# A change to a kernel

A Trainium2 kernel in Tile. Each change is traced through the code before it is run; then its result is given, and at the end why.

## The inputs

From the reference program:

~~~python
D_MODEL = 1024
BATCH = 1
SEQ = 512
DEPTH = 2
CHUNK = 64
LEFT_CHUNKS = 8
BAND = LEFT_CHUNKS + 1
ATTN_HEAD_DIM = 64
ATTN_HEADS = D_MODEL // ATTN_HEAD_DIM
MAX_REL = 256
DN_HEAD_DIM = 128
DN_HEADS = D_MODEL // DN_HEAD_DIM
DN_WIDTH = DN_HEADS * DN_HEAD_DIM
CONV_K = 4
D_FF = 4 * D_MODEL
EPS = 1e-6
N_MIXERS = 2
N_ATTN_LAYERS = (DEPTH + 1) // 2
N_DN_LAYERS = DEPTH // 2
DEPTH_2 = 1
HEAD_DIM = 64
Q_BLOCK = 128
NORM_EPS = 1e-6
REL_BUCKETS = 32
REL_MAX_DIST = 2048
A_HEADS = 8
A_IDX_HEADS = 4
A_IDX_DIM = 64
A_TOPK_MAX = 256
B_HEADS = 8
B_KV_HEADS = 2
B_GROUP = B_HEADS // B_KV_HEADS
B_CMP_LEN = 32
B_CMP_STRIDE = 16
B_SEL_LEN = 64
B_SEL_TOPK_MAX = 16
B_WINDOW = 512
B_Q_BLOCK = 64
C_GROUPS = ((128, 1), (512, 4), (2048, 16))
C_HEADS_PER_GROUP = 4
C_HEADS = C_HEADS_PER_GROUP * len(C_GROUPS)
C_PAD = 2048
REL_HEADS = A_HEADS + B_HEADS + C_HEADS
D_FF_2 = ((8 * D_MODEL + 3 * 256 - 1) // (3 * 256)) * 256
IN_TOTAL = sum(IN_SIZES)
def setup_inputs(seed=0):
    out = dict(first_inputs(seed))
    for name, value in second_inputs(seed + 1).items():
        if name != "x":
            out[name + "_2"] = value
    return out
def setup_inputs(seed=0):
    import zlib
    import numpy as np
    out = dict(_drawn_inputs(seed))
    spreads = {}
    factors = {'attn_norm': 6.085,
     'attn_rel_bias': 3.071,
     'dn_norm': 18.388,
     'dn_head_norm': 29.528,
     'mlp_norm': 8.0,
     'qk_norm_g_2': 3.003}
    for name, (base, spread) in spreads.items():
        noise = np.random.default_rng([zlib.crc32(name.encode()), seed]).standard_normal(out[name].shape)
        drawn = base * np.exp(spread * noise) if base else spread * noise
        out[name] = jnp.asarray(drawn.astype(out[name].dtype))
    for name, factor in factors.items():
        out[name] = (out[name] * factor).astype(out[name].dtype)
    return out
~~~

## The kernel

This version passes the check below. Parts that the changes do not touch are left out, as marked.

~~~python
import numpy as np
import concourse.bass as bass
import concourse.bacc as bacc
import concourse.tile as tile
from concourse import mybir
from concourse.bass_utils import run_bass_kernel_spmd
F32 = mybir.dt.float32
F32R = mybir.dt.float32r
AF = mybir.ActivationFunctionType
ALU = mybir.AluOpType
PSUM = bass.MemoryType.PSUM
P = 128
T = 512
KD = 8
NEG = -1e30
class Flow:
    LAT = {"PE": 190.0, "DVE": 140.0, "ACT": 150.0, "POOL": 200.0, "DMA": 2000.0}
    def __init__(self):
        self.th = []
        self.done = set()
        self.eng = dict.fromkeys(self.LAT, 0.0)
# ... lines 22 to 25 left out
    def note(self, e, cost, outs, ins):
        t = self.eng[e]
        for x in ins:
            r = self.ready.get(x)
            if r is not None:
                t = max(t, r[0] if r[1] != e else r[0] - self.LAT[e])
        for x in outs:
            u = self.used.get(x)
            if u is not None and u[1] != e:
                t = max(t, u[0])
        t += cost
        self.eng[e] = t
        for x in outs:
            self.ready[x] = (t + self.LAT[e], e)
        for x in list(ins) + list(outs):
            u = self.used.get(x)
            if u is None or u[0] < t + 60.0:
# ... lines 43 to 45 left out
    def add(self, gen, prio=0):
        self.th.append([prio, len(self.th), gen, None, ()])
        self.th.sort(key=lambda h: (h[0], h[1]))
    def step(self, h):
# ... lines 50 to 55 left out
        if isinstance(r, str):
            h[3] = r
        elif r is not None:
            h[4] = [x if isinstance(x, str) else x.tensor.name for x in r]
    def when(self, h):
        t = 0.0
        for x in h[4]:
            if x[0] == "@":
                t = max(t, self.eng[x[1:]] - 1500.0)
            elif x[0] == "#":
                n = int(x[2:] or 1)
                r = self.ring.get(x[1], ())
                if len(r) + n > self.bufs[x[1]]:
                    t = max(t, sorted(self.free(y) for y in r)[n - 1 - self.bufs[x[1]] + len(r)])
            elif x in self.ready:
                t = max(t, self.ready[x][0])
        return t
    def run(self):
        while self.th:
            ok = [h for h in self.th if h[3] is None or h[3] in self.done]
            assert ok, [h[3] for h in self.th]
            now = self.eng["PE"] + 30.0
            for h in ok:
                if self.when(h) <= now:
                    break
# ... lines 81 to 83 left out
class Eng:
    def __init__(self, flow, e, name):
        self._f, self._e, self._n = flow, e, name
    def __getattr__(self, op):
        fn = getattr(self._e, op)
        def call(*a, **k):
            ap = lambda x: hasattr(x, "tensor") and hasattr(x, "free_size")
            out = a[0] if a else k["out"]
            ins = [x for x in list(a[1:]) + [v for n, v in k.items() if n not in ("out", "accum_out")] if ap(x)]
# ... lines 93 to 97 left out
            if self._n == "PE":
# ... lines 99 to 101 left out
                elif ins[0].dtype == F32R:
# ... lines 103 to 106 left out
                if tp is not None and f.col is not None and tp[1] != f.col:
                    c, f.col = 20.0, None
                else:
                    f.col = None if tp is None else tp[1]
# ... lines 111 to 130 left out
class Chip:
    def __init__(self, flow, nc):
        self.tensor = Eng(flow, nc.tensor, "PE")
        self.vector = Eng(flow, nc.vector, "DVE")
        self.scalar = Eng(flow, nc.scalar, "ACT")
        self.gpsimd = Eng(flow, nc.gpsimd, "POOL")
        self.sync = Eng(flow, nc.sync, "DMA")
class Kern:
    def __init__(self, tc, I, O):
        self.tc, self.I, self.O = tc, I, O
        self.flow = Flow()
        self.nc = Chip(self.flow, tc.nc)
# ... lines 143 to 149 stand in the diff
        return self.sb.tile([parts, cols], dt, name=f"t{self.n}", tag=tag, bufs=self.bufs[tag])
    def pt(self, tag, cols=T):
        self.n += 1
        t = self.ps.tile([P, cols], F32, name=f"p{self.n}", tag=tag, bufs=self.pbufs[tag])
        ring = self.ring.setdefault(tag, [])
        f = self.flow
        if len(ring) == self.pbufs[tag]:
            old = min(ring, key=f.free)
            ring.remove(old)
            f.used[t.tensor.name] = f.used.get(old, (0.0, None))
        ring.append(t.tensor.name)
        return t
    def split(self, src, w=T, tag=None, n=1):
        hi = self.tl(w, F32R, tag=tag)
        lo = self.tl(w, F32R, tag=tag)
        for i in range(n):
            c = slice(i * w // n, (i + 1) * w // n)
            self.nc.scalar.copy(hi[:, c], src[:, c])
            self.nc.vector.tensor_tensor(lo[:, c], src[:, c], hi.bitcast(F32)[:, c], ALU.subtract)
        return hi, lo
    def w_plan(self, chunks):
        self.wq = chunks
        self.wdma = self.wsplit = 0
        self.wraw, self.wt = {}, {}
    def w_dma(self, upto):
        while self.wdma < min(upto, len(self.wq)):
            src, w = self.wq[self.wdma]
            r = self.tl(w, tag="wr")
            n = 2 if self.wdma == 0 else 1
            for i in range(n):
                c = slice(i * w // n, (i + 1) * w // n)
                self.nc.sync.dma_start(r[:, c], src[:, c])
            self.wraw[self.wdma] = r
            self.wdma += 1
    def w_need(self, i, old=None):
        old = i if old is None else old
        self.w_dma(old + self.bufs["wh"] // 2 + 3)
        while self.wsplit < min(old + self.bufs["wh"] // 2, len(self.wq)):
            j = self.wsplit
            self.w_dma(j + 1)
            self.wt[j] = self.split(self.wraw.pop(j), self.wq[j][1], tag="wh", n=2 if j == 0 else 1)
            self.wsplit += 1
        return self.wt[i]
    def mm3(self, ps, a, b, first, last):
        mm = self.nc.tensor.matmul
        mm(ps, a[0], b[0], start=first, stop=False)
        mm(ps, a[0], b[1], start=False, stop=False)
        mm(ps, a[1], b[0], start=False, stop=last)
    def dense(self, base, ntile, h, evac, lead=2, keys=None):
        nk = len(h)
        def one(ps, j, k, old):
            if j == 0 and keys and k in keys:
                yield keys[k]
            f = j * nk + k
            wh, wl = self.w_need(base + f // 8, base + old // 8)
            yield [wh, wl, *h[k]]
            c = (f % 8) * P
            self.mm3(ps, (wh[:, c:c + P], wl[:, c:c + P]), h[k], k == 0, k == nk - 1)
        j = 0
        while j < ntile:
            g = min(lead, ntile) if j == 0 else 1
            pss = []
            for jj in range(j, j + g):
                ps = self.pt("d")
                pss.append(ps)
                for k in range(nk - (1 if g > 1 else 0)):
                    yield from one(ps, jj, k, jj * nk + k if g == 1 else j * nk)
            for jj in range(j, j + g):
                if g > 1:
                    yield from one(pss[jj - j], jj, nk - 1, jj * nk + nk - 1)
# ... lines 220 to 226 left out
    def sq_add(self, s, x, scale=1.0):
        sq = self.tl()
        self.nc.scalar.activation(sq, x, AF.Square, scale=scale)
        if s is not None:
            self.nc.vector.tensor_tensor(sq, sq, s, ALU.add)
        return sq
    def rstd(self, ss=None, ones=None):
        ps = self.pt("t")
        self.nc.tensor.matmul(ps, self.ones_m if ones is None else ones,
                              self.ss if ss is None else ss, start=True, stop=True)
        r = self.tl(tag="r")
        self.nc.scalar.activation(r, ps, AF.Ln, bias=self.eps)
        self.nc.scalar.activation(r, r, AF.Exp, scale=-0.5)
        return r
    def rcols(self, r):
        ps = self.pt("t")
        for i in range(4):
            self.nc.tensor.matmul(ps[:, i:i + 1], r[:, i * P:(i + 1) * P], self.ident[:, 0:1],
                                  start=True, stop=True)
        c = self.cs.tile([P, 4], F32, name=f"rc{self.n}", tag="rc", bufs=2)
        self.nc.vector.tensor_copy(c, ps[:, 0:4])
        return c
    def prep(self, x, w):
        hi, lo = self.tl(dt=F32R), self.tl(dt=F32R)
        self.nc.scalar.activation(hi, x, AF.Copy, scale=w)
        self.nc.vector.scalar_tensor_tensor(lo, x, w, hi.bitcast(F32), ALU.mult, ALU.subtract)
        return hi, lo
    def setup(self, ctx, wq):
        tc, nc = self.tc, self.nc
        self.bufs = dict(t=70, h=18, wr=3, wh=6, r=3, S=3)
        self.pbufs = self.flow.bufs = dict(d=3, s=2, t=2, m=1)
        self.sb = ctx.enter_context(tc.tile_pool(name="sb", bufs=1))
        self.cs = ctx.enter_context(tc.tile_pool(name="cs", bufs=1))
        self.dr = ctx.enter_context(tc.tile_pool(name="dr", bufs=1, space=bass.MemoryType.DRAM))
        self.ps = ctx.enter_context(tc.tile_pool(name="ps", bufs=1, space=PSUM))
        ctx.enter_context(tc.manual_schedule())
        self.w_plan(wq)
        cv = self.I["cvec"]
        self.cv = self.cs.tile([P, cv.shape[1]], F32, name="cv")
        nc.sync.dma_start(self.cv, cv)
        self.x = []
        for k in range(KD):
            x = self.tl()
            nc.sync.dma_start(x, self.I["xT"][k])
            self.x.append(x)
            if k == 0:
                self.w_dma(1)
        self.w_dma(3)
        self.ident = self.cs.tile([P, P], F32, name="ident")
        nc.gpsimd.memset(self.ident, 1.0)
        nc.gpsimd.affine_select(self.ident, self.ident, pattern=[[1, P]], compare_op=ALU.is_equal,
                                fill=0.0, base=0, channel_multiplier=-1)
        self.ones_m = self.cs.tile([P, P], F32, name="ones_m")
        nc.vector.memset(self.ones_m, 1.0 / 1024)
        self.eps = self.cs.tile([P, 1], F32, name="eps")
        nc.vector.memset(self.eps, 1e-6)
        v = lambda n, i, w: self.cv[:, CV[n] + i:CV[n] + i + w]
# ... lines 284 to 286 left out
    def vec(self, name, i=0):
        o = CV[name] + i
        return self.cv[:, o:o + 1]
    def attn1_items(self, q, k, v, ot):
# ... lines 291 to 293 left out
        def scores(pair, qt, g):
            w = (qt + 1) * P
            s = [self.pt("s"), self.pt("s")]
            for i, (x, y) in enumerate(((0, 0), (0, 1), (1, 0))):
                for a in range(2):
                    r = slice(a * 64, a * 64 + 64)
                    nc.tensor.matmul(s[a][:, :w], q[pair][x][r, qt * P:(qt + 1) * P],
                                     k[pair][y][r, :w], start=(i == 0), stop=(i == 2))
            pr = []
            nm = self.cs.tile([P, 4], F32, name=f"nm{self.n}", tag="nm", bufs=6)
            for a in range(2):
# ... lines 305 to 308 left out
                pr.append(sb)
            for a in range(2):
                nc.scalar.activation(pr[a][:, :w], pr[a][:, :w], AF.Exp, bias=nm[:, a:a + 1],
                                     scale=-1.0, accum_out=nm[:, 2 + a:3 + a])
            nc.vector.reciprocal(nm[:, 0:2], nm[:, 2:4])
            for a in range(2):
                nc.vector.tensor_scalar(pr[a][:, :w], pr[a][:, :w], nm[:, a:a + 1], None, op0=ALU.mult)
            return pr
        def trans(pair, qt, pr):
            w = (qt + 1) * P
            pts = []
# ... lines 320 to 343 left out
        todo, todo2 = [], []
        def tail(keep):
            if len(todo) > keep:
                it = todo.pop(0)
                yield it[2] + ["#t2"]
                todo2.append(it[:2] + (trans(*it),))
            if len(todo2) > keep or (todo2 and not todo):
                it = todo2.pop(0)
                yield it[2]
                pv(*it)
# ... lines 354 to 359 left out
        for pair in range(8):
# ... lines 361 to 370 left out
    def attn1(self):
# ... lines 372 to 381 left out
        q, kk, v, ot = {}, {}, [[None, None] for _ in range(4)], {}
        self.flow.add(self.attn1_items(q, kk, v, ot), 0)
        R = [None, None]
# ... lines 385 to 388 left out
            def f(j, ps):
                fin()
                t = self.tl()
                nc.vector.tensor_tensor(t, ps, R[0], ALU.mult)
                if scale == 1.0:
                    dst[key] = self.split(t)
                else:
                    hi, lo = self.tl(dt=F32R), self.tl(dt=F32R)
                    nc.scalar.activation(hi, t, AF.Copy, scale=scale)
                    nc.vector.scalar_tensor_tensor(lo, t, scale, hi.bitcast(F32), ALU.mult, ALU.subtract)
                    dst[key] = (hi, lo)
            return f
        base = 0
        for pair in range(8):
# ... lines 403 to 405 left out
            if pair % 2 == 0:
# ... lines 407 to 409 left out
                for tok in range(4):
                    ps = self.pt("d")
                    for k in range(KD):
                        wh, wl = self.w_need(base + k // 4, base)
# ... lines 414 to 433 left out
        yield from self.dense(base, 8, OT(), wo, lead=2, keys={i: f"o{i}" for i in range(8)})
# ... lines 435 to 438 left out
        base = self.wbase
# ... lines 440 to 489 left out
        pt = self.pt("t")
# ... lines 491 to 495 left out
        self.be = cs.tile([P, 4, 8], F32, name="be")
# ... lines 497 to 527 left out
    def dn_head(self, h, cv, gc):
# ... lines 529 to 634 left out
        py = self.pt("s")
# ... lines 636 to 664 left out
        S = None
        for c in range(4):
# ... lines 667 to 684 left out
            S = ns
# ... lines 686 to 688 left out
        oc = self.tl()
# ... lines 690 to 692 left out
        ps = self.pt("t")
        mm(ps, self.c_ones128, sq, start=True, stop=True)
        nc.scalar.activation(sq, ps, AF.Ln, bias=self.eps)
        nc.scalar.activation(sq, sq, AF.Exp, scale=-0.5)
        nc.vector.tensor_tensor(oc, oc, sq, ALU.mult)
        self.on[h] = oc
        self.flow.done.add(f"on{h}")
    def delta(self, nextvec):
        nc = self.nc
        h = self.h
        base = self.wbase
# ... lines 704 to 709 left out
        self.on = {}
# ... lines 711 to 714 left out
            nc.vector.tensor_tensor(y[0:40, :], ps[0:40, :], st["R"][0:40, :], ALU.mult)
# ... lines 716 to 718 left out
        cv = {}
        def conv(i):
            def f(j, ps):
                y, c = self.tl(), self.tl()
                nc.vector.tensor_tensor(y, ps, st["R"], ALU.mult)
                w = lambda t: self.vec("conv", t * 24 + i)
                nc.scalar.activation(c, y, AF.Copy, scale=w(3))
                for t in range(3):
                    s = 3 - t
                    nc.vector.scalar_tensor_tensor(c[:, s:], y[:, :T - s], w(t), c[:, s:], ALU.mult, ALU.add)
                cl.append(c)
# ... lines 730 to 743 left out
                nc.vector.tensor_tensor(t, ps, st["R"], ALU.mult)
# ... lines 745 to 759 left out
        yield from self.dense(base, 8, y, wo, lead=2)
# ... lines 761 to 766 left out
    def b2_norm(self):
# ... lines 768 to 771 left out
        ps = self.pt("t")
        nc.tensor.matmul(ps, self.ones_m, self.ssb, start=True, stop=True)
# ... lines 774 to 776 left out
        R = self.tl(tag="r")
        nc.scalar.activation(R, t, AF.Ln, bias=self.eps)
        nc.scalar.activation(R, R, AF.Exp, scale=-0.5)
        nc.vector.tensor_tensor(R, R, Rf, ALU.mult)
        self.R = R
        self.flow.done.add("R")
        self.xd = []
        for k in range(KD):
            yield [self.x[k], "@DVE"]
            nc.vector.scalar_tensor_tensor(self.x[k], self.x[k], self.vec("final_norm", k), Rf, ALU.mult, ALU.mult)
            self.xd.append(self.dr.tile([P, T], F32, name=f"xd{k}"))
# ... lines 788 to 794 left out
        ps = self.pt("t")
        nc.tensor.matmul(ps, self.c_blk, sq, start=True, stop=True)
        nc.scalar.activation(sq, ps, AF.Ln, bias=self.eps)
# ... lines 798 to 808 left out
    def scaled(self, ps, parts=slice(0, P)):
        t = self.tl()
        self.nc.vector.tensor_tensor(t[parts, :], ps[parts, :], self.R[parts, :], ALU.mult)
        return t
    def soft_scores(self, groups, qt, joint):
# ... lines 814 to 817 left out
        for gi, g in enumerate(groups):
# ... lines 819 to 827 left out
            pr = []
# ... lines 829 to 840 left out
        for gi, (pr, w) in enumerate(out):
# ... lines 842 to 845 left out
        if joint:
# ... lines 847 to 851 left out
        for gi, (pr, w) in enumerate(out):
            for a in range(2):
                c = a if joint else 2 * gi + a
                gate = groups[gi].get("gate")
                if gate is None:
                    nc.vector.tensor_scalar(pr[a][:, :w], pr[a][:, :w], nm[:, c:c + 1], None, op0=ALU.mult)
                else:
                    nc.vector.tensor_scalar(pr[a][:, :w], pr[a][:, :w], nm[:, c:c + 1], gate[a],
                                            op0=ALU.mult, op1=ALU.mult)
        return out
    def soft_trans(self, ps):
        nc = self.nc
        res = []
        for pr, w in ps:
            o = []
            for a in range(2):
                yield [pr[a], "#t"]
                t = self.pt("t")
                for kt in range(w // P):
                    nc.tensor.transpose(t[:, kt * P:(kt + 1) * P], pr[a][:, kt * P:(kt + 1) * P], self.ident)
                d = self.tl(w)
                if a == 0:
                    nc.scalar.copy(d[:, :w], t[:, :w])
                else:
                    nc.vector.tensor_copy(d[:, :w], t[:, :w])
                o.append(d)
            res.append(o)
        return res
    def soft_pv(self, o, groups, pts, qt, first=True):
        nc = self.nc
        mms = [(gi, g, kt) for gi, g in enumerate(groups) for kt in range(*g["kr"])]
        for i, (gi, g, kt) in enumerate(mms):
            c = (kt - g["kr"][0]) * P
            for a in range(2):
                nc.tensor.matmul(o[a * 64:a * 64 + 64, qt * P:(qt + 1) * P], g["v"](kt, a), pts[gi][a][:, c:c + P],
                                 start=(first and i == 0), stop=(i == len(mms) - 1), tile_position=(0, a * 64))
# ... lines 888 to 909 stand in the diff
                yield it
                continue
            pair, qt, groups, joint, pre = it
            pr = yield from self.soft_scores(groups, qt, joint)
            if prev:
                yield from tail(*prev)
            prev = (pair, qt, groups, pre, pr)
        yield from tail(*prev)
        self.flow.done.add(tag)
    def bias2(self, h, w=T):
        b = self.I["bias2"]
        t = self.tl(w)
        self.nc.sync.dma_start(t, b[h][:, T - w:])
        return t
    def dsa_index(self, qt, iq, ik, iw, masks):
        nc = self.nc
        yield "idx"
        yield "ik"
# ... lines 928 to 933 stand in the diff
                for a in range(2):
                    r = slice(a * 64, a * 64 + 64)
                    nc.tensor.matmul(s[a][:, :w], iq[p][x][r, qt * P:(qt + 1) * P], ik[y][r, :w],
                                     start=(i == 0), stop=(i == 2))
            for a in range(2):
                c = iw[:, qt, 2 * p + a:2 * p + a + 1]
                if p == 0 and a == 0:
                    nc.vector.tensor_scalar(acc[:, :w], s[a][:, :w], 0.0, c, op0=ALU.max, op1=ALU.mult)
                else:
                    t = self.tl()
                    nc.scalar.activation(t[:, :w], s[a][:, :w], AF.Relu)
                    nc.vector.scalar_tensor_tensor(acc[:, :w], t[:, :w], c, acc[:, :w], ALU.mult, ALU.add)
        d = slice(qt * P, w)
        nc.vector.tensor_tensor(acc[:, d], acc[:, d], self.c_tri, ALU.add)
        for i in range(16):
            yield [acc, "@DVE"]
            mx = self.cs.tile([P, 8], F32, name=f"mx{self.n}", tag="mx", bufs=6)
            self.n += 1
            nc.vector.max(out=mx, in_=acc[:, :w])
            nc.vector.match_replace(out=acc[:, :w], in_to_replace=mx, in_values=acc[:, :w], imm_value=-3e38)
        yield [acc, "@DVE"]
        nc.vector.tensor_scalar(acc[:, :w], acc[:, :w], -2e38, NEG, op0=ALU.is_gt, op1=ALU.mult)
        masks[qt] = acc
        self.flow.done.add(f"mask{qt}")
    def dsa_items(self, q, ak, av, masks):
        nc = self.nc
        yield "ak"
        for pair in range(4):
            yield f"aq{pair}"
            q[pair] = self.split(q[pair])
            gt = [self.bias2(2 * pair + a) for a in range(2)]
            for qt in range(4):
                w = (qt + 1) * P
                if qt:
                    yield f"mask{qt}"
                    bias = []
                    for a in range(2):
                        m = self.tl(w)
                        nc.gpsimd.tensor_tensor(m[:, :w], gt[a][:, T - w:], masks[qt][:, :w], ALU.add)
                        bias.append(m[:, :w])
                else:
                    bias = [g[:, T - w:] for g in gt]
                yield (pair, qt, [dict(q=q[pair], k=ak, kr=(0, qt + 1), bias=bias,
                                       v=lambda kt, a: av[:, kt, :])], False, None)
    def nsa_compress(self, kc, vc, kcmp, vz):
        nc = self.nc
        mm = nc.tensor.matmul
        yield "kcvc"
        pos = self.cs.tile([P, 32], F32, name="cpos")
        nc.sync.dma_start(pos, self.I["cmp_pos"])
        nc.gpsimd.memset(vz, 0.0)
        hi, lo = self.tl(32, F32R), self.tl(32, F32R)
        for i, src in ((0, kc), (1, vc)):
# ... lines 987 to 993 stand in the diff
                for g in range(2):
                    mv = src[g][:, 2 * lp:2 * lp + 16 * 30 + 1:16]
                    mm(ps[0:64, g * 32:g * 32 + 31], wl, mv, start=(lp == 0 and g == 0), stop=(lp == 15 and g == 1),
# ... lines 997 to 1009 left out
            if i == 0:
# ... lines 1011 to 1022 left out
                nc.scalar.copy(hi, f)
                nc.vector.tensor_tensor(lo, f, hi.bitcast(F32), ALU.subtract)
                kcmp += [hi, lo]
            else:
# ... lines 1027 to 1031 left out
                for qt in range(4):
                    nc.vector.tensor_copy(vz[qt * 32:qt * 32 + 32, qt * P:(qt + 1) * P], ps[0:32, 0:P])
        self.flow.done.add("cmp")
    def nsa_cmp_probs(self, q, kcmp, gate):
# ... lines 1036 to 1038 left out
        for qt in range(4):
# ... lines 1040 to 1044 left out
        sb = self.tl(256)
# ... lines 1046 to 1064 left out
        nc.scalar.copy(d, t[:, 0:256])
        return d
    def nsa_stream(self, q, kk, kcmp, vsw, vz, gates, ot):
        nc = self.nc
        gw = gates.rearrange("p t (h b) -> p t h b", b=3)
        box = {}
        def items():
            yield "kw"
            yield "vsw"
            yield "cmp"
            for pair in range(4):
                yield f"bq{pair}"
                q[pair] = self.split(q[pair])
                hd = (pair, pair + 4)
                gt = [self.bias2(8 + h) for h in hd]
                d = yield from self.nsa_cmp_probs(q[pair], kcmp, [gw[:, :, h, 0] for h in hd])
                def pre(o, qt, d=d):
                    for a in range(2):
                        nc.tensor.matmul(o[a * 64:a * 64 + 64, qt * P:(qt + 1) * P],
                                         vz[:, qt * P + a * 64:qt * P + a * 64 + 64], d[:, a * P:(a + 1) * P],
                                         start=True, stop=False, tile_position=(0, a * 64))
                for qt in range(4):
                    bias = [g[:, T - (qt + 1) * P:] for g in gt]
                    yield (pair, qt, [dict(q=q[pair], k=kk[b], kr=(0, qt + 1), bias=bias,
                                           gate=[gw[:, qt, h, 1 + b:2 + b] for h in hd],
                                           v=lambda kt, a, b=b: vsw[kt // 2][:, (kt % 2) * 256 + b * P + a * 64:
                                                                              (kt % 2) * 256 + b * P + a * 64 + 64])
# ... lines 1092 to 1097 stand in the diff
                q[g, pair], k[g, pair] = self.split(q[g, pair]), self.split(k[g, pair])
            gt = [[self.bias2(16 + g * 4 + 2 * pair + a, 256 if g == 0 else T) for a in range(2)] for g in range(3)]
            for qt in range(4):
                gs = []
                for g in range(3):
                    kr = (max(0, qt - 1), qt + 1) if g == 0 else (0, qt + 1)
                    w = (kr[1] - kr[0]) * P
                    gs.append(dict(q=q[g, pair], k=k[g, pair], kr=kr, bias=[x[:, (256 if g == 0 else T) - w:] for x in gt[g]],
                                   v=lambda kt, a, g=g, p=pair: v[g][kt // 2][:, (kt % 2) * 256 + p * P + a * 64:
                                                                               (kt % 2) * 256 + p * P + a * 64 + 64]))
                yield (pair, qt, gs, True, None)
    def nproj(self, base, h, dst, col, key):
        for tok in range(4):
            ps = self.pt("d")
            for k in range(KD):
                wh, wl = self.w_need(base + k // 4, base)
                yield [wh, wl]
                c = (k % 4) * 256
                ts = slice(tok * P, (tok + 1) * P)
                self.mm3(ps[:, :256], (h[k][0][:, ts], h[k][1][:, ts]), (wh[:, c:c + 256], wl[:, c:c + 256]),
                         k == 0, k == KD - 1)
            self.nc.scalar.activation(dst[tok // 2][:, (tok % 2) * 256:(tok % 2) * 256 + 256], ps[:, :256],
                                      AF.Copy, scale=col[:, tok:tok + 1])
        self.flow.done.add(key)
    def block2(self):
        nc, fl = self.nc, self.flow
        h = self.h
        base = self.wbase
        self.b2_consts()
        fl.add(self.b2_norm(), 1)
        ak, iq, ik, aq, oa = [], {}, [], {}, {}
        misc = {}
        av = self.tl(256)
        av3 = av.rearrange("p (t c) -> p t c", c=64)
        cs = self.cs
        gates = cs.tile([P, 4, 24], F32, name="gates")
        iw = cs.tile([P, 4, 4], F32, name="iw")
        def ak_task(t):
            yield [t]
            h1, l1 = self.tl(dt=F32R), self.tl(dt=F32R)
            lo, hi = slice(0, 64), slice(64, P)
            for a in (lo, hi):
                nc.scalar.copy(h1[a, :], t[hi, :])
            nc.vector.tensor_tensor(l1[hi, :], t[hi, :], h1.bitcast(F32)[hi, :], ALU.subtract)
            nc.scalar.copy(l1[lo, :], l1.bitcast(F32)[hi, :])
            ik.extend([h1, l1])
            fl.done.add("ik")
            yield from self.headnorm(t, 1)
            h2, l2 = self.tl(dt=F32R), self.tl(dt=F32R)
            for a in (lo, hi):
                nc.scalar.copy(h2[a, :], t[lo, :])
            nc.vector.tensor_tensor(l2[lo, :], t[lo, :], h2.bitcast(F32)[lo, :], ALU.subtract)
            nc.scalar.copy(l2[hi, :], l2.bitcast(F32)[lo, :])
            ak.extend([h2, l2])
            fl.done.add("ak")
        def misc_task(t):
            yield [t, "#t"]
            ps = self.pt("t")
            for r in range(4):
                nc.tensor.transpose(ps[:, r * P:(r + 1) * P], t[:, r * P:(r + 1) * P], self.ident)
            p3 = ps.rearrange("p (t c) -> p t c", c=P)
            nc.vector.tensor_copy(av3, p3[:, :, 0:64])
            nc.vector.tensor_copy(iw, p3[:, :, 88:92])
            nc.scalar.activation(gates, p3[:, :, 64:88], AF.Sigmoid)
            fl.done.add("idx")
# ... lines 1163 to 1185 stand in the diff
                    s = slice(g * 64, g * 64 + 64)
                    nc.vector.tensor_tensor(dst[g][0:64, :], ps[s, :], self.R[s, :], ALU.mult)
                    nc.vector.tensor_tensor(dst[g][64:128, 0:T - 1], ps[s, 1:], self.R[s, 1:], ALU.mult)
# ... lines 1189 to 1257 stand in the diff
        for k in range(KD):
            self.x.append(self.tl())
            nc.sync.dma_start(self.x[k], self.xd[k])
        def wo(j, ps):
            nx = self.x[j]
            nc.vector.tensor_tensor(nx, ps, nx, ALU.add)
            self.h.append(self.prep(nx, self.vec("norm2", j)))
            self.ss_add(nx)
        yield from self.dense(base, 8, acc, wo, lead=2)
        self.wbase = base + 8
    def ffn(self):
        nc = self.nc
        h, base = self.h, self.wbase
        R = None
        u = []
        sg = []
        def gu(j, ps):
            nonlocal R
            if R is None:
                R = self.rstd()
            if j % 2 == 0:
                t = self.tl()
                nc.vector.tensor_tensor(t, ps, R, ALU.mult)
                nc.scalar.activation(t, t, AF.Silu)
                sg.append(t)
            else:
                t = sg.pop()
                nc.vector.tensor_tensor(t, t, ps, ALU.mult)
                u.append(self.split(t))
        yield from self.dense(base, 44, h, gu, lead=2)
        base += 44
        def down(j, ps):
            t = self.tl()
            nc.vector.tensor_tensor(t, ps, R, ALU.mult)
# ... lines 1292 to 1297 stand in the diff
_o = 0
for _n, _w in CVEC:
    CV[_n] = _o
# ... lines 1301 to 1304 left out
def tmode(w):
    k, n = w.shape
    a = w.reshape(k // P, P, n // P, P).transpose(2, 0, 1, 3).reshape(-1, 8, P, P)
    return np.ascontiguousarray(a.transpose(0, 2, 1, 3).reshape(-1, P, 8 * P))
def nmode(w):
    k, n = w.shape
    a = w.reshape(2, 4, P, n // 256, 256).transpose(3, 0, 2, 1, 4)
    return np.ascontiguousarray(a.reshape(-1, P, 1024))
# ... lines 1313 to 1315 left out
def rows(v):
    o = np.zeros((P, 1), v.dtype)
    o[:len(v), 0] = v
    return o
def masks():
# ... lines 1321 to 1324 left out
    m = [np.where(k >= p, 0.0, NEG), np.where(k < p, 0.0, -NEG), np.zeros((P, 256)),
         (p == 127) & (k >= 0), f == l, (l % 2 == 1) & (f == l - 1),
         np.ones((P, P)), np.full((P, P), 1.0 / 128)]
    for b in (2, 4, 8, 16, 32):
        m.append(((l // b) % 2 == 0) & (f // b == l // b + 1))
    oh = np.zeros((2, 8, 4, P), np.float32)
    for h in range(8):
        oh[h // 4, h, h % 4] = 1.0
    return (np.ascontiguousarray(np.concatenate([a.astype(np.float32) for a in m], axis=1)),
            oh.reshape(2, 8, 4 * P))
def lay(a):
# ... lines 1336 to 1343 left out
    o["cmask"], o["coh"] = masks()
    w = g("dn_w_in")[0]
    wq, wk, wv, wz = (tmode(w[:, i * 1024:(i + 1) * 1024]) for i in range(4))
    ab = np.zeros((1024, P), w.dtype)
    ab[:, 0:8] = w[:, 4096:4104]
    ab[:, 32:40] = w[:, 4104:4112]
    parts = [tmode(ab)[0]]
    for h in range(8):
        parts += [wk[h], wq[h], wv[h]]
    parts += list(wz) + list(tmode(g("dn_w_o")[0]))
    o["w2"] = np.stack(parts)
# ... lines 1355 to 1358 left out
    wq, wk = tmode(w[:, :1024]), tmode(w[:, 1024:2048])
    wv = nmode(w[:, 2048:])
    parts = []
    for p in range(8):
        parts += [wq[p], wk[p]]
        if p % 2 == 0:
            parts += [wv[p], wv[p + 1]]
    parts += list(tmode(g("attn_w_o")[0]))
    o["w1"] = np.stack(parts)
    for i in range(2):
        up, dn = g("mlp_w_up")[i], g("mlp_w_down")[i]
        parts = []
        for hf in range(2):
            parts.append(tmode(up[:, hf * 2048:(hf + 1) * 2048]))
            parts.append(tmode(dn[hf * 2048:(hf + 1) * 2048]))
        o[f"wm{i}"] = np.concatenate(parts)
    lay2(o, g)
    return o
def lay2(o, g):
    w = g("w_in_2")[0]
    off = np.cumsum([0, 512, 64, 64, 256, 64, 4, 512, 768, 24, 2304, 3072])
    a_q, a_k, a_v, i_q, i_k, i_w, b_q, b_kv, b_g, c_qkv, mix = (w[:, off[i]:off[i + 1]] for i in range(11))
    kc, vc, ks, vs, kw, vw = (b_kv[:, i * P:(i + 1) * P] for i in range(6))
    cat = lambda *x: np.concatenate(x, axis=1)
# ... lines 1383 to 1401 stand in the diff
    o["w3"] = np.concatenate(parts)
    o["cmp_w"] = np.ascontiguousarray(
        g("nsa_cmp_w_2")[0].reshape(2, 16, 2, 64, 64).transpose(0, 2, 3, 1, 4).reshape(2, P, 1024))
# ... lines 1405 to 1422 left out
def wlist(I):
    q = []
    for n in ("w1", "wm0", "w2", "wm1", "w3"):
        if n not in I:
            continue
# ... lines 1428 to 1444 left out
def kernel(**inputs):
    ins = lay(inputs)
    nc = bacc.Bacc("TRN2", target_bir_lowering=False, num_devices=1)
    I = {n: nc.dram_tensor(n, a.shape, mybir.dt.from_np(a.dtype), kind="ExternalInput").ap() for n, a in ins.items()}
# ... lines 1449 to 1454 left out
~~~

## The check

Each version is built for the chip and then run in the instruction-level simulator with its race detector on. The run must end, and the outputs must be finite and agree with the reference within bounds. A version can fail by a data race, a semaphore race, a deadlock, NaN or inf, wrong values, a read of memory that it has not written, or a refusal by the build. The simulator fills memory that was never written with NaN and refuses most reads of bytes that still belong to an earlier tile. Tile gives a tile its slot at its first write; tiles of one tag take their slots in the order in which the code first writes them, while other ready work may be reordered; a deadlock over slots is found when the kernel is built. The race detector takes semaphore waits and drains, with what follows from them, as order. Queue order serves between TensorE's matmuls and transposes, except in the row-tile case below; on another engine it does not order a compute instruction's write after an earlier compute instruction's read, whatever the distance. It also counts as data races, when nothing orders them, two engines on one PSUM bank and 32-partition quadrant, reads included; two matmuls from different row tiles of one tiling mode into one bank and quadrant; and two Pool instructions in which different Q7 cores both read or both write the same 16 partitions, the cores being counted from each operand's start partition. A wait on an engine's compute instruction covers its earlier compute instructions. Most reads of SBUF or PSUM bytes last written under another tensor's name are refused, padding included.

## Change 1, to the kernel above

~~~diff
--- before.py
+++ after.py
@@ -143,7 +143,6 @@
         self.ring = self.flow.ring = {}
         self.n = 0
         self.cnt = {}
-        self.flow.done.add("mfree")
     def tl(self, cols=T, dt=F32, parts=P, tag=None):
         self.n += 1
         tag = tag or ("t" if cols > 256 else "h")
@@ -888,22 +887,19 @@
     def soft_stream(self, items, ot, tag):
         nc = self.nc
         prev = None
-        ob = {}
         def tail(pair, qt, groups, pre, pr):
             pts = yield from self.soft_trans(pr)
-            yield [p for o in pts for p in o]
+            yield [*(p for o in pts for p in o), "#m"]
+            o = self.pt("m")
             if qt == 0:
-                while "mfree" not in self.flow.done:
-                    yield "mfree"
-                self.flow.done.discard("mfree")
-                ob[pair] = self.pt("m")
+                ot[pair] = self.tl()
             if pre:
-                pre(ob[pair], qt)
-            self.soft_pv(ob[pair], groups, pts, qt, first=pre is None)
+                pre(o, qt)
+            self.soft_pv(o, groups, pts, qt, first=pre is None)
+            c = slice(qt * P, (qt + 1) * P)
+            nc.scalar.copy(ot[pair][:, c], o[:, c])
             if qt == 3:
-                ot[pair] = self.tl()
-                nc.scalar.copy(ot[pair], ob.pop(pair))
-                self.flow.done.add("mfree")
+                ot[pair] = self.split(ot[pair])
                 self.flow.done.add(f"{tag}{pair}")
         for it in items:
             if isinstance(it, (str, list)):
@@ -928,6 +924,7 @@
         w = (qt + 1) * P
         acc = self.tl()
         for p in range(2):
+            yield f"iq{p}"
             yield [*iq[p], *ik, "#s2"]
             s = [self.pt("s"), self.pt("s")]
             for i, (x, y) in enumerate(((0, 0), (0, 1), (1, 0))):
@@ -987,7 +984,7 @@
             w = [self.tl(), self.tl()]
             for j in range(2):
                 nc.sync.dma_start(w[j], self.I["cmp_w"][i, :, j * T:(j + 1) * T])
-            yield [w[1], *src, "#s"]
+            yield [w[1], *src, "#s2"]
             ps = self.pt("s")
             for lp in range(16):
                 wl = w[lp // 8][:, (lp % 8) * 64:(lp % 8) * 64 + 64]
@@ -1092,6 +1089,7 @@
                                       for b in range(2)], False, pre)
         yield from self.soft_stream(items(), ot, "ob")
     def dil_items(self, q, k, v):
+        yield "ob"
         for pair in range(2):
             yield f"cq{pair}"
             for g in range(3):
@@ -1163,23 +1161,15 @@
         masks = {}
         for qt in (3, 2, 1):
             fl.add(self.dsa_index(qt, iq, ik, iw, masks), 4)
-        pend = []
-        yield from self.dense(base, 2, h, lambda j, ps: pend.append(ps), lead=2)
-        yield "R"
-        self.rc = self.rcols(self.R)
-        fl.add(ak_task(self.scaled(pend[0])), 1)
-        iq[0] = self.split(self.scaled(pend[1]))
-        base += 2
-        yield from self.dense(base, 1, h, lambda j, ps: iq.__setitem__(1, self.split(self.scaled(ps))))
-        yield from self.dense(base + 1, 1, h, lambda j, ps: fl.add(misc_task(self.scaled(ps)), 1))
-        base += 2
         def qk(dst, key, gain, done, split=False):
             return lambda j, ps: fl.add(self.qk_task(self.scaled(ps), gain, dst, key, done, split), 1)
-        kc = [self.tl(), self.tl()]
-        vc = [self.tl(), self.tl()]
-        vz = self.tl()
+        kc, vc, vz = [self.tl(), self.tl()], [self.tl(), self.tl()], self.tl()
         vsw = [self.tl(), self.tl()]
+        cv = [[self.tl(), self.tl()] for _ in range(3)]
         kcmp, kk, bq, ob = [], {}, {}, {}
+        cq, ck, oc = {}, {}, {}
+        acc, mg = [], {}
+        pend = []
         def stack(dst, done):
             def f(j, ps):
                 for g in range(2):
@@ -1189,69 +1179,57 @@
                 if done:
                     fl.done.add(done)
             return f
-        fl.add(self.nsa_compress(kc, vc, kcmp, vz), 2)
-        fl.add(self.nsa_stream(bq, kk, kcmp, vsw, vz, gates, ob), 2)
-        yield from self.dense(base, 1, h, stack(kc, None))
-        yield from self.dense(base + 1, 1, h, stack(vc, "kcvc"))
-        del kc, vc
-        yield from self.dense(base + 2, 1, h, qk(kk, 0, 3, ("kw", 2), True))
-        yield from self.dense(base + 3, 1, h, qk(kk, 1, 3, ("kw", 2), True))
-        base += 4
-        yield from self.nproj(base, h, vsw, self.rc, "vsw")
-        base += 2
-        for i in range(4):
-            yield from self.dense(base, 1, h, qk(bq, i, 2, (f"bq{i}", 1)))
-            base += 1
-        for i in range(4):
-            yield from self.dense(base, 1, h, qk(aq, i, 0, (f"aq{i}", 1)))
-            base += 1
-        acc = []
-        mg = {}
         def mix(br):
-            nonlocal base
             mg[br] = []
             yield from self.dense(base, 8, h, lambda j, ps: mg[br].append(self.scaled(ps)), lead=1)
-            base += 8
-        def branch(br, o, nk, last=False):
-            nonlocal base
-            hk = [self.split(o.pop(i)) for i in range(nk)]
             for t in mg[br]:
                 nc.scalar.activation(t, t, AF.Sigmoid)
+        def branch(br):
+            o, nk, tag = ((oa, 4, "oa"), (ob, 4, "ob"), (oc, 2, "oc"))[br]
+            yield tag
             def y(j, ps):
                 t = mg[br][j]
                 nc.vector.tensor_tensor(t, t, ps, ALU.mult)
-                if br == 1:
+                if len(acc) < 8:
                     acc.append(t)
                 else:
                     nc.vector.tensor_tensor(acc[j], acc[j], t, ALU.add)
-                    if last:
+                    if br == 2:
                         acc[j] = self.split(acc[j])
                 mg[br][j] = None
-            yield from self.dense(base, 8, hk, y, lead=1)
-            base += nk
-        yield from mix(1)
-        yield from mix(0)
-        yield "ob"
-        fl.add(self.soft_stream(self.dsa_items(aq, ak, av3, masks), oa, "oa"), 2)
-        yield from branch(1, ob, 4)
-        cq, ck, oc = {}, {}, {}
-        cv = [[self.tl(), self.tl()] for _ in range(3)]
-        for g in range(3):
-            yield from self.nproj(base, h, cv[g], self.rc, f"cv{g}x")
-            base += 2
-        dil = self.soft_stream(self.dil_items(cq, ck, cv), oc, "oc")
-        for pair in range(2):
-            for g in range(3):
-                yield from self.dense(base, 1, h, qk(ck, (g, pair), 5, (f"cq{pair}", 6)))
-                yield from self.dense(base + 1, 1, h, qk(cq, (g, pair), 4, (f"cq{pair}", 6)))
-                base += 2
-            if pair == 0:
-                yield "oa"
-                fl.add(dil, 2)
-                yield from branch(0, oa, 4)
-        yield from mix(2)
-        yield "oc"
-        yield from branch(2, oc, 2, last=True)
+            yield from self.dense(base, 8, [o.pop(i) for i in range(nk)], y, lead=1)
+        one = lambda f: self.dense(base, 1, h, f)
+        def index_q(i):
+            def f(j, ps):
+                iq[i] = self.split(self.scaled(ps))
+                fl.done.add(f"iq{i}")
+            return f
+        part = {"iq": lambda i: one(index_q(i)),
+                "ai": lambda i: one(lambda j, ps: fl.add(ak_task(self.scaled(ps)), 1)),
+                "kc": lambda i: one(stack(kc, None)), "vc": lambda i: one(stack(vc, "kcvc")),
+                "kk": lambda i: one(qk(kk, i, 3, ("kw", 2), True)),
+                "vs": lambda i: self.nproj(base, h, vsw, self.rc, "vsw"),
+                "bq": lambda i: one(qk(bq, i, 2, (f"bq{i}", 1))),
+                "aq": lambda i: one(qk(aq, i, 0, (f"aq{i}", 1))),
+                "cv": lambda i: self.nproj(base, h, cv[i], self.rc, f"cv{i}x"),
+                "ck": lambda i: one(qk(ck, (i // 2, i % 2), 5, (f"cq{i % 2}", 6))),
+                "cq": lambda i: one(qk(cq, (i // 2, i % 2), 4, (f"cq{i % 2}", 6))),
+                "mg": mix, "ym": branch}
+        for qt in (3, 2, 1):
+            fl.add(self.dsa_index(qt, iq, ik, iw, masks), 4)
+        fl.add(self.nsa_compress(kc, vc, kcmp, vz), 2)
+        fl.add(self.nsa_stream(bq, kk, kcmp, vsw, vz, gates, ob), 2)
+        fl.add(self.soft_stream(self.dsa_items(aq, ak, av3, masks), oa, "oa"), 3)
+        fl.add(self.soft_stream(self.dil_items(cq, ck, cv), oc, "oc"), 3)
+        yield from self.dense(base, 2, h, lambda j, ps: pend.append(ps), lead=2)
+        yield "R"
+        self.rc = self.rcols(self.R)
+        fl.add(misc_task(self.scaled(pend[0])), 1)
+        qk(kk, 0, 3, ("kw", 2), True)(1, pend[1])
+        base += 2
+        for n, i in ORDER[2:]:
+            yield from part[n](i)
+            base += CHUNKS[n] if n != "ym" else (4, 4, 2)[i]
         self.ss_begin()
         self.h = []
         self.x = []
@@ -1292,6 +1270,12 @@
             nc.vector.tensor_tensor(t, t, self.x[j], ALU.add)
             nc.sync.dma_start(self.O["out"][j], t)
         yield from self.dense(base, 8, u, down, lead=1)
+ORDER = ([("mi", 0), ("kk", 0), ("kc", 0), ("vc", 0), ("kk", 1), ("vs", 0), ("bq", 0), ("ai", 0), ("bq", 1), ("iq", 0),
+          ("iq", 1), ("bq", 2), ("bq", 3), ("aq", 0), ("aq", 1), ("aq", 2), ("aq", 3), ("cv", 0), ("cv", 1), ("cv", 2),
+          ("ck", 0), ("cq", 0), ("ck", 2), ("cq", 2), ("ck", 4), ("cq", 4), ("mg", 1), ("ym", 1),
+          ("ck", 1), ("cq", 1), ("ck", 3), ("cq", 3), ("ck", 5), ("cq", 5), ("mg", 0), ("ym", 0), ("mg", 2), ("ym", 2)])
+CHUNKS = {n: 1 for n in ("mi", "kk", "kc", "vc", "bq", "ai", "iq", "aq", "ck", "cq")}
+CHUNKS.update(vs=2, cv=2, mg=8)
 CVEC = [("attn_norm", 8), ("mlp_norm", 16), ("dn_norm", 8), ("final_norm", 8), ("norm1", 8), ("norm2", 8),
         ("conv", 96), ("dt_bias", 1), ("a_log", 1), ("head_norm", 1), ("qkg", 6), ("fn1", 8)]
 CV = {}
@@ -1383,19 +1367,13 @@
     pairs = np.array([0, 4, 1, 5, 2, 6, 3, 7])
     perm = (pairs[:, None] * 64 + np.arange(64)).reshape(-1)
     br = [g(f"w_branch_{c}_2")[0] for c in "abc"]
+    br[1] = br[1][perm]
     cq, ck = (tmode(c_qkv[:, i * 768:(i + 1) * 768]) for i in range(2))
-    cv = nmode(c_qkv[:, 1536:])
-    m = [tmode(mix[:, i * 1024:(i + 1) * 1024]) for i in range(3)]
-    parts = [tmode(cat(a_k, i_k)), tmode(i_q),
-             tmode(cat(a_v, b_g, i_w, np.zeros((1024, 36), w.dtype))),
-             tmode(kc), tmode(vc), tmode(ks), tmode(kw), nmode(cat(vs, vw)), tmode(b_q[:, perm]), tmode(a_q),
-             m[1], m[0], tmode(br[1][perm]), cv]
-    for p in range(2):
-        for i in range(3):
-            parts += [ck[2 * i + p][None], cq[2 * i + p][None]]
-        if p == 0:
-            parts.append(tmode(br[0]))
-    parts += [m[2], tmode(br[2]), tmode(g("w_out_2")[0])]
+    w = {"mi": tmode(cat(a_v, b_g, i_w, np.zeros((1024, 36), w.dtype))), "ai": tmode(cat(a_k, i_k)), "iq": tmode(i_q),
+         "kc": tmode(kc), "vc": tmode(vc), "kk": tmode(cat(ks, kw)), "vs": nmode(cat(vs, vw)),
+         "bq": tmode(b_q[:, perm]), "aq": tmode(a_q), "cv": nmode(c_qkv[:, 1536:]), "ck": ck, "cq": cq, "mg": tmode(mix)}
+    parts = [tmode(br[i]) if n == "ym" else w[n][i * CHUNKS[n]:(i + 1) * CHUNKS[n]] for n, i in ORDER]
+    parts.append(tmode(g("w_out_2")[0]))
     gate, up = (tmode(g("w_ffn_in_2")[0][:, i * 2816:(i + 1) * 2816]) for i in range(2))
     parts.append(np.stack([gate, up], axis=1).reshape(-1, P, 1024))
     parts.append(tmode(g("w_ffn_out_2")[0]))
~~~

### Trace

1. The hunks in order.
 - The `"mfree"` token goes.
 - `tail` takes a fresh `pt("m")` (ring of 1) per `qt`, copies columns `c` into an SBUF tile `ot[pair]`, and splits it at `qt == 3`.
 - `dsa_index` waits for `iq{p}`.
 - `nsa_compress` asks for `"#s2"`.
 - `dil_items` waits for `"ob"`.
 - `block2` is driven by `ORDER`, and every stream is added at the start.
 - `CHUNKS` is new, and `lay2` packs weights by `ORDER`.

2. Weights. `tmode` gives one chunk per 128 output columns for K=1024.
 - `cat(ks, kw)` gives two chunks, ks then kw, matching `kk` 0 and 1.
 - `mix` gives 24, sliced 8 at a time, equal to the old per-branch `tmode`.
 - `nmode` on 768 columns gives 6 chunks, 2 per `cv`. `nproj` reads `base + k // 4`, so 2.
 - `ck[i]` lands at key `(i // 2, i % 2)`, and the old packing used `ck[2 * i + p]`: equal.
 - A 512x1024 branch matrix gives 32/8 = 4 chunks and the 256-row one gives 2, which is `(4, 4, 2)[i]`. `br[1][perm]` is kept.
 Layout and `base` agree.

3. `base` in closures. `mix`, `branch` and the lambdas read the cell when their generator starts, and it changes only after `yield from` ends. At the end `base` points at `w_out_2`. Nothing is stale.

4. The `acc` list. Order is ym 1, 0, 2. For br 1, j=0 sees length 0 and j=7 sees 7, so all append. br 0 adds; br 2 adds and splits. `dense(base, 8, acc, wo)` gets eight pairs.

5. PSUM tag `m`. For qt=0, `pt("m")`, then `pre` or `start=True` at i=0 on partitions 0-63 and 64-127. These are different quadrants, so neither start clears the other's bits. The copy reads only `o[:, c]`, which both halves wrote. No `yield` stands between `pt("m")` and the copy, so three streams cannot hold the one bank crosswise. The next tile waits for the ACT read, since Tile orders slot reuse. Could `split(ot[pair])` read unwritten columns? qt runs 0,1,2,3 in each stream, so all 512 are written first.

6. Waits. `iq[p]` is now set in a callback that adds `iq{p}` after the assignment, and `dsa_index` yields that name. `dil_items` yields a string, which `soft_stream` passes on with `isinstance(it, (str, list))`. `cv` entries precede all `ck`/`cq` in `ORDER`. `gates` and `av3` come from `misc_task`, priority 1, added before the later projections. `yield tag` in `branch` waits for `oa`, `ob` or `oc`, so `pop` finds pairs 0..3 or 0..1.

7. Duplicate threads. The context lines `for qt in (3, 2, 1): fl.add(self.dsa_index(...), 4)` stay, and the diff adds the same loop again. Six threads run. Is the value wrong? Both compute the same mask from the same inputs, and `masks[qt] = acc` swaps in an equal tile. The values survive, but three more `acc` tiles of tag `t` exist, `iq` and `ik` (6 tiles) live longer, and DVE does twice the index work, which delays the other streams.

8. Tag `t` has 70 slots. The old version serialised its streams: `yield "ob"` before adding the dsa stream, `yield "oa"` before adding dil. Those waits are removed, so three streams now overlap. The `"#"` tokens count PSUM rings only; nothing printed throttles tag `t`. Do live tiles stay at or below 70?

9. Old tail for scale, during `mix(2)` with dil pair 1 at qt=3: h 16, acc 8, mg 8, cv 6, q/k splits 12, bias 4 (the g=0 ones are tag `h`), probabilities 4 + 4 of the previous item, a transposed tile, finished outputs about 2. That is about 65, close under 70.

10. New code at the first gate. Main emits `cv` 0-2 and six `ck`/`cq`, then `mg` 1, then waits for `"ob"`. With nsa in pair 3, qt 3: h 16, mg 8, vz 1, vsw 2, kk 4, bq 2, bias 2, finished ob pairs 3x2 plus 1 = 7, probabilities and transposes about 9, aq 4, ak 2, masks 3, cv 6, ck/cq 6. The sum is 72, before any dsa work tiles or the extra accs. The `split` at `qt == 3` also doubles each finished output, where the old stream kept one tile per pair until `branch`. Nsa may finish before main gets there, so this moment alone is not certain.

11. New code between ym 1 and ym 0. Dsa and dil both have priority 3, and dil is released by `ob`. Suppose dsa is done: h 16, acc 8, oa 8 (held split until ym 0), cv 6, dil pair 0 splits 12, bias 4, work 9, ot 1 make 64. Main, as filler, adds pair 1 `ck`/`cq` 6, giving 70, then `mg` 0 up to 8, giving 78. If dil is already on pair 1: 16+8+8+6+12+4+9+2+8 = 73. If dsa is unfinished, its ak, aq, masks and bias tiles come on top. Dil ending before `mg` 0 is filled would avoid it, and the duplicate DVE work pushes the other way.

12. Consequence. A tile takes its slot at its first write, in code order. With 70 tiles that all have later readers, the 71st write waits for a release, and when every such release itself stands behind that write there is a cycle. For example `mg` tiles wait while `acc`, `oa` and `h` are released only by later main work. That cycle is found at build. The exact interleaving depends on `Flow` lines left out, so the count is an estimate.

13. Other places. `"#s2"` is a stricter wait only. `del kc, vc` affects Python names, while slots follow accessors. `mx` tiles (6) are written and read within one step.

14. Weighing: packing, PSUM and values hold. The one fault in sight is slot demand on tag `t`, about 72 to 79 against 70 at two moments, after the gates that limited it were removed and an output split and repeated index threads were added. The forecast is a slot deadlock found when the kernel is built, with the schedule's hidden timing as the remaining doubt.

Verdict before the run: it deadlocks (chance of passing: 36 in 100).

### Result

The version deadlocked.

~~~text
DeadlockException: Deadlock detected!
Tile p2729_14565 (needed by I-14567, InstMatmult from kernel.py::129) is waiting for a slot of tag 's' of pool 'ps' (bufs=2); all of that tag's slots are held by p2723_14539, p2724_14540.
Tile t2720_14531 (needed by I-14532, InstTensorTensor from kernel.py::129) is waiting for a slot of tag 't' of pool 'sb' (bufs=70); all of that tag's slots are held by t2042_10899, t2043_10900, t2054_10971, t2055_10972, t2066_11045, t2067_11046, t2078_11119, t2079_11120, t2090_11193, t2091_11194, t2102_11267, t2103_11268, t2114_11341, t2115_11342, t2126_11415, t2127_11416, t2135_11434, t2136_11435, t2137_11436, t2138_11437, t2139_11438, t2140_11439, t2141_11440, t2142_11441, t2143_11442, t2167_11589, t2168_11590, t2199_11838, t2200_11839, t2234_12085, t2235_12086, t2236_12087, t2237_12088, t22 [cut]
If the tiles on a line above must be live at the same time, raise bufs= for their tag or give some of them another tag.
  line 1428, in kernel: with tile.TileContext(nc) as tc:
~~~

## Trying a fix

Steps 7, 8 and 10 found this. `t2720_14531` lacks one of 70 `t` slots; `p2729_14565` waits for `s`, held by `p2723_14539` and `p2724_14540`, likely as a consequence. The streams and `mix` need gates again, and the index loop must run once.

~~~diff
--- before.py
+++ after.py
@@ -955,4 +955,5 @@
     def dsa_items(self, q, ak, av, masks):
         nc = self.nc
+        yield "ob"
         yield "ak"
         for pair in range(4):
@@ -1090,5 +1091,5 @@
         yield from self.soft_stream(items(), ot, "ob")
     def dil_items(self, q, k, v):
-        yield "ob"
+        yield "ym0"
         for pair in range(2):
             yield f"cq{pair}"
@@ -1181,4 +1182,5 @@
             return f
         def mix(br):
+            yield ("oa", "ob", "oc0")[br]
             mg[br] = []
             yield from self.dense(base, 8, h, lambda j, ps: mg[br].append(self.scaled(ps)), lead=1)
@@ -1199,4 +1201,5 @@
                 mg[br][j] = None
             yield from self.dense(base, 8, [o.pop(i) for i in range(nk)], y, lead=1)
+            fl.done.add(f"ym{br}")
         one = lambda f: self.dense(base, 1, h, f)
         def index_q(i):
@@ -1216,6 +1219,4 @@
                 "cq": lambda i: one(qk(cq, (i // 2, i % 2), 4, (f"cq{i % 2}", 6))),
                 "mg": mix, "ym": branch}
-        for qt in (3, 2, 1):
-            fl.add(self.dsa_index(qt, iq, ik, iw, masks), 4)
         fl.add(self.nsa_compress(kc, vc, kcmp, vz), 2)
         fl.add(self.nsa_stream(bq, kk, kcmp, vsw, vz, gates, ob), 2)
~~~

The dsa stream now follows `ob`, dil follows branch 0, and each `mix` starts only after outputs have drained. Estimated peaks on `t` are 63 under nsa, 66 under dsa and 65 under dil pair 1, before small temporaries. No gate waits on its own consumer. The remaining risks are late index operands, which could bring the nsa phase near 70, left-out temporaries, and the 18 slots of `h`. These leave some doubt, but a pass is likelier. Chance of passing: 77 in 100.

The patched version passed the check.

The pass confirms slot demand on `t` as the fault; neither a gate nor the removal of the second index loop ran alone, and nothing ran on a chip. The patch cures it, likely with more order than needed: dsa no longer overlaps nsa or dil, and neither `mix` 0 nor `mix` 1 fills a wait for its branch. "Need gates again" is false for `mix`, which had no gate of its own. "After outputs have drained" is false: `mix` 2 starts at `oc0`. Peaks rest partly on left-out lines. Splitting outputs in `branch` was another place.

## Why change 1 failed

A tile's first write needs a free slot of its tag, and a slot comes free only after its tile's last use. When every holder's last use stands behind the waiting write, the build finds a deadlock, as the check's slot rule says. Before the change, main added dsa after `"ob"` and dil after `"oa"`, ran one index loop, and split finished outputs only in `branch`.

On a chip. The build stops while the instructions are being ordered, so no program exists and nothing reaches a chip.

The trace in hindsight. The forecast of the trace was right. Steps 7 and 10 and the part of step 8 on the tokens decided it: a doubled index loop, no throttle on `t`, and an estimate of 72 against 70, which recounts correctly but leaves out `iq` and `ik`, 6 tiles. Step 8 is false in "three streams now overlap": `dil_items` begins with `yield "ob"`, so at most nsa with dsa, or dsa with dil, run together. Step 14's "about 72 to 79" has no source for 79; the counts were 72, 73 and 78. Step 11's later moment was likely not reached, since the printed holders fit `vz` and `vsw` still being live. Steps 9 to 11 use estimated work tiles, and the interleaving rests on left-out `Flow` lines. The runs settle that 70 slots were exhausted and that the patched version fits in the same 70, not which gate was needed.

To carry over. When a change removes waits between streams that share one pool tag, add up the live tiles of that tag at each remaining gate, including duplicated threads and outputs split early, and compare the sum with `bufs`, as PSUM ring tokens do not limit an SBUF tag.
